# A change to a kernel

A Trainium2 kernel in raw Bass. Each change is traced through the code before it is run; then its result is given, and at the end why.

## The inputs

From the reference program:

~~~python
D_MODEL = 1024
BATCH = 1
SEQ = 512
DEPTH = 2
GRID_W = 64
CTX_LEN = 256
N_MIXERS = 2
NORM_EPS = 1e-6
MLA_HEADS = 8
QK_NOPE = 128
QK_ROPE = 64
V_DIM = 128
Q_LORA = 256
KV_LORA = 128
MLA_WIDTH = MLA_HEADS * V_DIM
MLA_IN_WIDTH = Q_LORA + KV_LORA + QK_ROPE + MLA_WIDTH
ROPE_AXIS_DIM = QK_ROPE // 2
ROPE_THETA = 10000.0
Q_BLOCK = 128
FOURIER_WIDTH = D_MODEL
FOURIER_GROUPS = 8
FOURIER_GROUP_DIM = FOURIER_WIDTH // FOURIER_GROUPS
N_MLA_LAYERS = (DEPTH + 1) // 2
N_FOURIER_LAYERS = DEPTH // 2
ADA_STD = 0.5 * D_MODEL ** -0.5
DEPTH_2 = 1
MOBA_HEADS = 8
MOBA_HEAD_DIM = 64
MOBA_BLOCK = 256
MOBA_TOPK = 3
MOBA_Q_CHUNK = 32
GLA_HEADS = 4
GLA_DK = D_MODEL // 2 // GLA_HEADS
GLA_DV = D_MODEL // GLA_HEADS
GLA_GATE_RANK = 16
GLA_GATE_TAU = 16.0
GLA_CHUNK = 64
T5_BUCKETS = 32
T5_MAX_DIST = 128
D_FF = 4 * D_MODEL
EPS = 1e-6
MOBA_WIDTH = MOBA_HEADS * MOBA_HEAD_DIM
GLA_K_WIDTH = GLA_HEADS * GLA_DK
GLA_V_WIDTH = GLA_HEADS * GLA_DV
D_IN = sum(IN_SPLIT_SIZES)
def setup_inputs(seed=0):
    out = dict(first_inputs(seed))
    for name, value in second_inputs(seed + 1).items():
        if name != "x":
            out[name + "_2"] = value
    return out
def setup_inputs(seed=0):
    import zlib
    import numpy as np
    out = dict(_drawn_inputs(seed))
    spreads = {}
    factors = {'ctx': 7.263,
     'norm_g': 8.0,
     'b_ada': 3.451,
     'mla_g_qa': 8.0,
     'mla_g_kva': 8.0,
     'moba_q_norm_g_2': 8.0,
     'moba_k_norm_g_2': 8.0,
     'gla_gate_bias_2': 4.037,
     'gla_out_norm_g_2': 3.493,
     't5_bias_2': 3.232}
    for name, (base, spread) in spreads.items():
        noise = np.random.default_rng([zlib.crc32(name.encode()), seed]).standard_normal(out[name].shape)
        drawn = base * np.exp(spread * noise) if base else spread * noise
        out[name] = jnp.asarray(drawn.astype(out[name].dtype))
    for name, factor in factors.items():
        out[name] = (out[name] * factor).astype(out[name].dtype)
    return out
~~~

## The kernel

This version passes the check below. Parts that the changes do not touch are left out, as marked.

~~~python
import math
from contextlib import ExitStack
import numpy as np
import concourse.bass as bass
from concourse import mybir
P = 128
T = 512
TC = 256
TK = T + TC
D = 1024
KC = D // P
TT = T // P
EPS = 1e-6
NEG = -1e30
HEADS = 8
# ... lines 16 to 23 left out
MH = 8
MD = 64
BUCKETS = 32
MAX_DIST = 128
TOEP = T + P
GH = 4
DK = 128
DV = 256
RANK = 16
# ... lines 33 to 40 stand in the diff
for _n, _r in VECS:
    ROW[_n] = sum(r for _, r in VECS[:len(ROW)])
NROWS = sum(r for _, r in VECS)
def shape_constants():
    out = {}
    out["identity"] = np.eye(P, dtype=np.float32)
    pick = np.zeros((P, 224), np.float32)
# ... lines 48 to 85 left out
        self.sem, self.base, self.k = sem, 0, 0
# ... lines 87 to 95 left out
def build(nc, d):
# ... lines 97 to 101 left out
    with ctx:
        KB = 1024
        BASE = 16512
        def at(name, kb, shape, dt=f32):
            return nc.alloc_sbuf_tensor_at(name, shape, dt, offset=BASE + int(kb * KB))
        def sem(name):
            return ctx.enter_context(nc.semaphore(name))
        HT = at("residual", 0, [P, KC, T])
        UH = at("u_hi", 16, [P, KC, T], f32r)
        UL = at("u_lo", 32, [P, KC, T], f32r)
        RAW = at("w_raw", 48, [P, 2, KC * P])
        WH = at("w_hi", 56, [P, 4, KC * P], f32r)
        WL = at("w_lo", 72, [P, 4, KC * P], f32r)
        YH = at("y_hi", 88, [P, KC, T], f32r)
        YL = at("y_lo", 104, [P, KC, T], f32r)
        SG = at("gated", 120, [P, KC, T])
# ... lines 118 to 120 left out
        ONES = at("ones", 153, [P, P])
        COLS = at("cols", 153.5, [P, P])
        ADAL = [at(f"ada_lat{n}", 154 + 0.125 * n, [P, 24]) for n in range(2)]
        ADAC = at("ada_ctx", 154.25, [P, 16])
        MULL = [at(f"mul_lat{n}", 154.375 + 0.0625 * n, [P, KC]) for n in range(2)]
        MULC = at("mul_ctx", 154.5, [P, KC])
        CACT = at("c_act", 154.5625, [P, KC, 2])
        RSC = at("row_rstd", 154.6875, [P, 8])
        NMAX = at("neg_max", 154.75, [P, 4])
        PSUM_ = at("prob_sum", 154.8125, [P, 4])
        EPST = at("eps", 154.875, [P, 1])
# ... lines 132 to 136 left out
        SQ = at("squares", 160, [P, 2, T])
        E = at("stage", 164, [P, 2, T])
# ... lines 139 to 186 left out
        LWR = at("low_raw", 176, [P, KC, P])
        LWH, LWL = at("low_hi", 180, [P, KC, P], f32r), at("low_lo", 184, [P, KC, P], f32r)
        GLO = at("g_low", 188, [RANK, T])
        GUP = at("gate_up", 190, [RANK, T])
        MN = at("log_decay", 192, [P, GH, T])
        RST = at("chunk_starts", 202, [P, T])
        BT = at("decay_sum", 96, [P, GH, T])
        GQK = at("gqk", 168, [P, 4, T])
        SALL = at("states", 176, [P, NCH - 1, DV])
        SH, SL = at("states_hi", 183, [P, NCH - 1, DV], f32r), at("states_lo", 190, [P, NCH - 1, DV], f32r)
        KDH, KDL = at("kdec_hi", 197, [P, TT, DK], f32r), at("kdec_lo", 199, [P, TT, DK], f32r)
        AMH, AML = at("attn_hi", 201, [P, T], f32r), at("attn_lo", 203, [P, T], f32r)
# ... lines 199 to 205 stand in the diff
            return PB[:, b * T + o:b * T + o + n]
        def kv_bank(c):
            return bank(4 + 2 * (c % 2) + c // 4, DV, (c // 2) % 2 * DV)
        def f(ap):
            return ap.bitcast(f32)
        raw_full = [sem(f"raw_full{s}") for s in range(2)]
        hi_done = sem("w_hi_done")
        lo_done = sem("w_lo_done")
        tile_done = sem("tile_done")
# ... lines 215 to 249 left out
        o_mm, o_e, o_hi, o_lo = sem("pv_mm"), sem("o_gated"), sem("o_hi"), sem("o_lo")
# ... lines 251 to 267 left out
        M0 = TT * HEADS
        gm_s, bm_e = sem("gate_moba"), sem("branch_moba")
        s_low = sem("low_loaded")
        l_hi, l_lo, l_mm, l_cp, l_up = sem("low_hi_done"), sem("low_lo_done"), sem("low_mm"), sem("low_copied"), sem("gate_up_mm")
        l_abs, l_min, l_ln, b_done = sem("gate_abs"), sem("gate_min"), sem("gate_log"), sem("decay_done")
        g_raw, gv_hi, gv_lo = sem("gqk_copied"), sem("gv_hi_done"), sem("gv_lo_done")
        g_ex, g_e, g_hi, g_lo = sem("exp_done"), sem("qk_decayed"), sem("qk_hi_done"), sem("qk_lo_done")
        kd_d, kd_x, kd_e, kd_t = sem("kdec_exponent"), sem("kdec_exp"), sem("kdec_done"), sem("kdec_turned")
        kd_hi, kd_lo = sem("kdec_hi_done"), sem("kdec_lo_done")
# ... lines 277 to 283 stand in the diff
        toep = nc.dram_tensor("bias_scratch", (MH, P, TOEP), f32)
        OUT = at("out_rows", 16, [P, TT, D])
        block = ctx.enter_context(nc.Block())
        def raw_count(t0, i, j, per=4):
            return 16 * (t0 // 2 + j // 2 + 1) + (0 if i is None else 8 * per * i)
        def tile_no(t0, i, j, per=4):
            return t0 + j if i is None else per * i + (t0 + j)
# ... lines 291 to 300 left out
        def _(sp):
# ... lines 302 to 318 left out
            def load_tile(t0, i, j, src, k, per=4):
                if t0 or j >= 2:
                    sp.wait_ge(lo_done, tile_no(t0 - 1, i, j, per))
                sp.dma_start(RAW[:, j % 2, :].rearrange("p (k n) -> p k n", k=k), src.rearrange("(k p) n -> p k n", p=P))\
                    .then_inc(raw_full[j % 2], 16)
            def load(t0, n, w, c0):
                if n == 1:
                    for j in range(4):
                        load_tile(t0, None, j, w[:, c0 + j * P:c0 + (j + 1) * P], KC)
                else:
                    with sp.Fori(0, n) as i:
                        for j in range(4):
                            load_tile(t0, i, j, w[:, bass.ds(4 * P * i + (c0 + j * P), P)], KC)
# ... lines 332 to 339 left out
            sp.dma_start(toep.ap(), BROW[:].unsqueeze(1).to_broadcast([MH, P, TOEP])).then_inc(bias_out, 16)
# ... lines 341 to 346 left out
            for r in range(8):
                if r >= 2:
                    sp.wait_ge(ada_used, r - 1)
                if r == 3:
                    gate_tile(2)
                    gate_tile(3)
                    sp.wait_ge(tile_done, 4)
# ... lines 354 to 356 left out
            def head_weights(i):
                for j in range(4):
                    sp.wait_ge(lo_done, tile_no(HD - 1, i, j))
# ... lines 360 to 369 left out
            sp.wait_ge(o_lo, HEADS)
# ... lines 371 to 377 left out
            mw, kw, vw = MH * MD, GH * DK, GH * DV
            sp.wait_ge(f_lo, KC)
            sp.wait_ge(bias_out, 16)
            sp.dma_start(BIAS[:], bass.AP(toep, P - 1, [[TOEP - 1, P], [P * TOEP, MH], [1, T]])).then_inc(s_bias, 16)
            load(MV, 1, w, 2 * mw)
            with sp.Fori(0, 2) as i:
                for j in range(4):
                    load_tile(MQ, i, j, w[:, bass.ds(2 * P * i + (mw * (j // 2) + P * (j % 2)), P)], KC, 8)
                for j in range(4):
                    load_tile(MQ + 4, i, j, w[:, bass.ds(4 * P * i + (3 * mw + 2 * kw + vw + RANK + vw + P * j), P)], KC, 8)
            for j in range(4):
                load_tile(BM, None, j, d["w_branch_moba_2"][:, 2 * P * j:2 * P * (j + 1)], 4)
            sp.wait_ge(o_lo, HEADS + MH)
            sp.dma_start(CMASK[:], d["chunk_causal"]).then_inc(s_mask, 16)
            low = 3 * mw + 2 * kw + vw
            sp.dma_start(LWR[:], w[:, low:low + P].rearrange("(k p) n -> p k n", p=P)).then_inc(s_low, 16)
# ... lines 394 to 403 stand in the diff
            def quarter(i):
                for b in range(8):
                    c = slice(D * 3 + P * b, D * 3 + P * (b + 1)) if i is None else bass.ds(D * i + P * b, P)
                    load_tile(FF + 48 * (i is None) + (b // 4) * 4, i, b % 4, d["w_up_2"][:, c], KC, 16)
                for b in range(8):
                    r = slice(D * 3, D * 4) if i is None else bass.ds(D * i, D)
                    load_tile(FF + 48 * (i is None) + 8 + (b // 4) * 4, i, b % 4, d["w_down_2"][r, P * b:P * (b + 1)], KC, 16)
# ... lines 411 to 417 left out
            sp.wait_ge(out_s, 16 * TT)
        @block.gpsimd
        def _(pool):
            def split_lo(t0, i, j, per=4):
                pool.wait_ge(hi_done, tile_no(t0 + 1, i, j, per))
                pool.tensor_tensor(WL[:, j, :], RAW[:, j % 2, :], f(WH[:, j, :]), ALU.subtract).then_inc(lo_done, 1)
# ... lines 424 to 427 left out
            def add_square(n, c, slot):
                pool.wait_ge(norm["sq"], so_far(n, "sq") + c + 1)
                pool.wait_ge(norm["acc"], so_far(n, "acc") + c + 2)
                pool.tensor_tensor(ACC[:], ACC[:], SQ[:, slot, :], ALU.add).then_inc(norm["acc"], 1)
# ... lines 432 to 467 left out
            for j in range(4):
                pool.wait_ge(v_lo, j + 1)
                split_lo(MQ, None, j)
            with pool.Fori(0, 2) as i:
                for j in range(4):
                    split_lo(MQ + 4, i, j, 8)
                pool.wait_ge(q_lo, 4 * i + 4)
                for n in range(2):
                    for dst, src in ((VSH, VH), (VSL, VL)):
                        pool.tensor_copy(dst[:, n, :, :], f(src[:, :, bass.ds(2 * P * i + n * P, P)])).then_inc(vs_done, 1)
                for j in range(4):
                    split_lo(MQ + 8, i, j, 8)
            for j in range(4):
# ... lines 481 to 494 stand in the diff
                    split_lo(BG + 4, i, j)
            pool.wait_ge(norm["rstd"], so_far(2, "rstd") + 1)
            clear_sum(3)
            with pool.Fori(0, 2) as i:
                for j in range(4):
                    c = 4 * i + j
                    add_square(3, c, j % 2)
                    pool.wait_ge(norm["h"], so_far(3, "h") + c + 1)
                    split_lo(WO + 4, i, j)
            def quarter(i):
                t0 = FF + 48 * (i is None)
# ... lines 506 to 514 left out
        def _(act):
            def split_hi(t0, i, j, per=4):
                act.wait_ge(raw_full[j % 2], raw_count(t0, i, j, per))
                act.activation(WH[:, j, :], RAW[:, j % 2, :], ACT.Copy).then_inc(hi_done, 1)
            act.wait_ge(cols_done, 1)
            for n in range(2):
                act.activation(CACT[:, :, n], COLS[:, 8 * n:8 * n + 8], ACT.Silu).then_inc(cact_done, 1)
# ... lines 522 to 527 left out
            for m in range(TC // P):
                act.wait_ge(row_ss, TT + m)
                act.activation(JUNK[:], CTOK[:, m, :], ACT.Square, accum_out=RSC[:, TT + m:TT + m + 1]).then_inc(row_ss, 1)
            act.wait_ge(row_ss, 6)
            act.wait_ge(ones_set, 3)
            act.activation(RSC[:, 0:6], RSC[:, 0:6], ACT.Sqrt, scale=1.0 / D, bias=EPST[:]).then_inc(row_ss, 1)
# ... lines 534 to 541 left out
            for n in range(2 * KC):
                c, lat = n % KC, n < KC
                act.wait_ge(u0_e, n + 1)
                act.activation(UH[:, c, :] if lat else UCH[:, c, :], E[:, n % 2, 0:T if lat else TC], ACT.Copy).then_inc(u0_hi, 1)
            for j in range(4):
                act.wait_ge(tile_done, j + 1)
                if j < 2:
                    act.activation(CQ[:, j, :], bank(j), ACT.Copy).then_inc(a_raw, 1)
                    act.activation(SQ[:, j, :], bank(j), ACT.Square).then_inc(a_sq, 1)
# ... lines 551 to 577 left out
            with act.Fori(0, 2) as i:
# ... lines 579 to 597 left out
                def exps(j, q):
                    n = 16 * i + (4 * j + q)
                    act.wait_ge(s_max, n + 1)
                    act.activation(PA[:, q % 2, :], PB[:, (4 + 2 * (q % 2)) * T:(4 + 2 * (q % 2)) * T + TK], ACT.Exp, scale=MLA_SCALE,
                                   bias=NMAX[:, q % 2:q % 2 + 1], accum_out=PSUM_[:, q % 2:q % 2 + 1]).then_inc(s_exp, 1)
# ... lines 603 to 705 left out
            def u_hi(n):
                for c in range(KC):
                    act.wait_ge(norm["e"], so_far(n, "e") + c + 1)
                    act.activation(UH[:, c, :], E[:, c % 2, :], ACT.Copy).then_inc(norm["hi"], 1)
            u_hi(2)
            for m in range(TT):
                act.wait_ge(tile_done, MV + m + 1)
# ... lines 713 to 715 left out
            with act.Fori(0, 2) as i:
                def gate(j, b):
                    act.wait_ge(tile_done, tile_no(MQ + 5, i, j, 8))
                    act.activation(MX[:, 4 * i + j, :], bank(b), ACT.Copy).then_inc(gm_s, 1)
                    split_hi(MQ + 8, i, j, 8)
                act.wait_ge(o_lo, 4 * i + HEADS)
                for j in range(4):
                    act.wait_ge(tile_done, tile_no(MQ + 1, i, j, 8))
                    if j >= 2:
                        act.wait_ge(q_ss, 4 * i + (j - 1))
                    act.activation(SQ[:, j % 2, :], bank(j), ACT.Square).then_inc(q_sq, 1)
                    split_hi(MQ + 4, i, j, 8)
                act.wait_ge(q_ss, 4 * i + 4)
                act.activation(RROW[:], bank(4), ACT.Sqrt, scale=1.0 / MD, bias=EPST[:]).then_inc(q_rt, 1)
                gate(0, 6)
                for j in range(4):
                    act.wait_ge(q_e, 4 * i + (j + 1))
                    act.activation(QKH[:, j, :], E[:, j % 2, :], ACT.Copy).then_inc(q_hi, 1)
# ... lines 734 to 743 left out
                def output(m):
                    rows = slice(MD * (m % 2), MD * (m % 2 + 1))
                    act.wait_ge(o_mm, 4 * i + (HEADS + m + 1))
                    act.activation(YH[rows, 2 * i + m // 2, :], bank(m % 2)[rows, :], ACT.Copy).then_inc(o_hi, 1)
# ... lines 748 to 758 left out
                    turned(m, 2)
                    if m < 3:
                        exps(m + 1, 1)
                    turned(m, 3)
                    if m % 2 == 0:
                        gate(2 + m // 2, 2 + m // 2)
# ... lines 765 to 777 stand in the diff
                act.activation(BT[:, h, :], bank(h), ACT.Abs, bias=COLS[:, gb + h:gb + h + 1]).then_inc(l_abs, 1)
            act.wait_ge(l_abs, GH)
# ... lines 780 to 829 stand in the diff
                    c = 4 * i + j
                    act.wait_ge(tile_done, tile_no(BG + 1, i, j))
                    split_hi(BG + 4, i, j)
                    act.wait_ge(x_e, c + 1)
                    act.activation(UH[:, c, :], E[:, j % 2, :], ACT.Copy).then_inc(x_hi, 1)
            square_steps(3, WO)
            root(3, 4)
            u_hi(3)
            def quarter(i):
                t0 = FF + 48 * (i is None)
                at8 = lambda k: 24 + k if i is None else 8 * i + k
                for b in range(8):
                    j = b % 4
                    act.wait_ge(tile_done, tile_no(t0 + (b // 4) * 4 + 1, i, j, 16))
                    if b >= 2:
                        act.wait_ge(f_ylo, at8(b - 1))
                    act.activation(E[:, b % 2, :], bank(j), ACT.Relu).then_inc(f_r, 1)
                    split_hi(t0 + (b // 4) * 4 + 4, i, j, 16)
                    act.wait_ge(f_r, at8(b + 1))
                    act.activation(YH[:, b, :], E[:, b % 2, :], ACT.Square).then_inc(f_sq, 1)
                act.wait_ge(f_ylo, at8(8))
                for b in range(8 if i is not None else 4):
                    j = b % 4
                    act.wait_ge(tile_done, tile_no(t0 + 8 + (b // 4) * 4 + 1, i, j, 16))
# ... lines 854 to 861 left out
        def _(v):
            steps = Steps(link_s)
            def link(ins):
                ins.then_inc(link_s, 1)
                steps.k += 1
                v.wait_ge(link_s, steps.now())
            v.memset(ONES[:], 1.0).then_inc(ones_set, 1)
            v.memset(EPST[:], EPS).then_inc(ones_set, 1)
            v.memset(RSC[:], 0.0).then_inc(ones_set, 1)
            v.wait_ge(cols_t, 1)
            v.tensor_copy(COLS[:, 0:NROWS], bank(7, NROWS)).then_inc(cols_done, 1)
# ... lines 873 to 877 left out
            for m in range(TT):
                v.tensor_scalar(XTOK[:, m, :], XTOK[:, m, :], RSC[:, m:m + 1], None, ALU.mult).then_inc(x_scaled, 1)
            for m in range(TC // P):
                v.tensor_scalar(CTOK[:, m, :], CTOK[:, m, :], RSC[:, TT + m:TT + m + 1], None, ALU.mult).then_inc(x_scaled, 1)
            v.wait_ge(bias_mm, 1)
            v.wait_ge(s_t5, 48)
            v.tensor_tensor(BROW[:], PB[0:MH, 4 * T:4 * T + TOEP], MROW[:], ALU.add).then_inc(bias_row, 1)
# ... lines 885 to 892 left out
            for n in range(2 * KC + 1):
                if n < 2 * KC:
                    c, lat = n % KC, n < KC
                    mul, add = (MULL[0], ADAL[0]) if lat else (MULC, ADAC)
# ... lines 897 to 914 left out
            def modulation(r):
# ... lines 916 to 920 left out
                for k in range(1, KC):
                    ins = v.scalar_tensor_tensor(acc, w[:, k, :], CACT[:, k, 0:1], acc, ALU.mult, ALU.add)
# ... lines 923 to 948 left out
            with v.Fori(0, 2) as i:
# ... lines 950 to 965 left out
                def scale(j, q):
# ... lines 967 to 1113 left out
            with v.Fori(0, 2) as i:
# ... lines 1115 to 1117 left out
                def normed(j):
                    v.wait_ge(q_sp, 4 * i + (j + 1))
                    if j >= 2:
                        v.wait_ge(q_lo, 4 * i + (j - 1))
                    v.tensor_scalar(E[:, j % 2, :], bank(j), QGAIN[:] if j < 2 else COLS[:, ROW["k_norm"]:ROW["k_norm"] + 1], None, ALU.mult)\
                        .then_inc(q_g, 1)
                    v.wait_ge(q_g, 4 * i + (j + 1))
                    v.tensor_tensor(E[:, j % 2, :], bank(5 - j % 2), E[:, j % 2, :], ALU.mult).then_inc(q_e, 1)
                def low(j):
                    v.wait_ge(q_hi, 4 * i + (j + 1))
                    v.tensor_tensor(QKL[:, j, :], E[:, j % 2, :], f(QKH[:, j, :]), ALU.subtract).then_inc(q_lo, 1)
# ... lines 1129 to 1141 left out
                def scale(m, q):
# ... lines 1143 to 1145 left out
                    v.tensor_scalar(MP[:, x, 0:w], MP[:, x, 0:w], NMAX[:, x:x + 1], None, ALU.mult).then_inc(s_scaled, 1)
                def turned(m, q):
                    v.wait_ge(t_hi, 16 * i + (M0 + 4 * m + q + 1))
                    s = slice(q * P, (q + 1) * P)
                    v.tensor_tensor(MTL[:, 0:q + 1, s], bank(6 + q % 2, (q + 1) * P).rearrange("p (k n) -> p k n", n=P),
                                    f(MTH[:, 0:q + 1, s]), ALU.subtract).then_inc(t_lo, 1)
                def output(m):
                    rows = slice(MD * (m % 2), MD * (m % 2 + 1))
                    v.wait_ge(o_hi, 4 * i + (HEADS + m + 1))
                    v.tensor_tensor(YL[rows, 2 * i + m // 2, :], bank(m % 2)[rows, :], f(YH[rows, 2 * i + m // 2, :]), ALU.subtract)\
                        .then_inc(o_lo, 1)
# ... lines 1157 to 1159 left out
                for m in range(4):
# ... lines 1161 to 1166 left out
                    scale(m, 2)
                    turned(m, 1)
                    if m < 3:
                        top(m + 1, 0)
                    scale(m, 3)
                    turned(m, 2)
                    if m < 3:
                        top(m + 1, 1)
                        scale(m + 1, 0)
# ... lines 1176 to 1188 stand in the diff
            gb = ROW["gate_bias"]
            for h in range(GH):
                v.wait_ge(l_up, h + 1)
                v.tensor_scalar(MN[:, h, :], bank(h), COLS[:, gb + h:gb + h + 1], 0.0, ALU.add, ALU.min).then_inc(l_min, 1)
            v.wait_ge(l_ln, 1)
            v.wait_ge(l_min, GH)
            link(v.tensor_tensor(MN[:], MN[:], BT[:], ALU.subtract))
            for h in range(GH):
                v.tensor_tensor_scan(BT[:, h, :], RST[:], MN[:, h, :], 0.0, ALU.mult, ALU.add).then_inc(b_done, 1)
# ... lines 1198 to 1222 stand in the diff
                                      CMASK[:].unsqueeze(1).to_broadcast([P, TT, P]),
                                      bank(0).rearrange("p (k n) -> p k n", n=P)).then_inc(am_f, 1)
                    v.wait_ge(am_hi, n + 1)
# ... lines 1226 to 1262 stand in the diff
            steps.leave(2)
            with v.Fori(0, 2) as i:
                for j in range(4):
                    c = 4 * i + j
                    v.wait_ge(tile_done, tile_no(WO + 1, i, j))
                    v.tensor_tensor(HT[:, c, :], bank(j), HT[:, c, :], ALU.add).then_inc(norm["h"], 1)
            u_split(3, ROW["norm2"])
            def quarter(i):
                t0 = FF + 48 * (i is None)
                at8 = lambda k: 24 + k if i is None else 8 * i + k
                for b in range(8):
# ... lines 1274 to 1276 left out
                    v.tensor_tensor(YL[:, b, :], SQ[:, b % 2, :], f(YH[:, b, :]), ALU.subtract).then_inc(f_ylo, 1)
                for b in range(8):
                    v.wait_ge(tile_done, tile_no(t0 + 8 + (b // 4) * 4 + 1, i, b % 4, 16))
                    v.tensor_tensor(HT[:, b, :], bank(b % 4), HT[:, b, :], ALU.add).then_inc(f_h, 1)
# ... lines 1281 to 1286 left out
        def _(pe):
            def three(out, ah, al, bh, bl, first, last):
                pe.matmul(out, ah, bh, start=first, stop=False)
                pe.matmul(out, ah, bl, start=False, stop=False)
                return pe.matmul(out, al, bh, start=False, stop=last)
            def wsl(w, j, k):
                return w[:, j, k * P:(k + 1) * P]
            def product(t, j, xh, xl, n=KC, ready=None, before=0):
                pe.wait_ge(lo_done, t + 1)
                for k in range(n):
                    if ready is not None:
                        pe.wait_ge(ready, before + (k + 1))
                    mm = three(bank(j), wsl(WH, j, k), wsl(WL, j, k), xh[:, k, :], xl[:, k, :], k == 0, k == n - 1)
                mm.then_inc(tile_done, 1)
            def linear(t0, xh, xl, ready=None, before=0):
                with pe.Fori(0, 2) as i:
                    for j in range(4):
                        product(tile_no(t0, i, j), j, xh, xl, ready=ready if j == 0 else None, before=before)
# ... lines 1305 to 1309 left out
            pe.matmul(PB[0:MH, 5 * T:5 * T + P], T5[:], HOT[:, T:TOEP], start=True, stop=True).then_inc(bias_mm, 1)
# ... lines 1311 to 1505 left out
            def rows_product(t0, m, b, ready=None, before=0):
                s = slice(m * P, (m + 1) * P)
                out = bank(b).rearrange("p (a n) -> p a n", n=P)
                for k in range(KC):
                    if ready is not None:
                        pe.wait_ge(ready, before + k + 1)
                    mm = three(out, UH[:, k, s], UL[:, k, s], WH[:, :, k * P:(k + 1) * P], WL[:, :, k * P:(k + 1) * P],
                               k == 0, k == KC - 1)
                mm.then_inc(tile_done, 1)
# ... lines 1515 to 1517 left out
            with pe.Fori(0, 2) as i:
# ... lines 1519 to 1526 left out
                def gate(j, b):
# ... lines 1528 to 1530 left out
                    mm.then_inc(tile_done, 1)
                pe.wait_ge(o_lo, 4 * i + HEADS)
# ... lines 1533 to 1570 left out
                for m in range(4):
# ... lines 1572 to 1577 left out
                    if m < 3:
                        scores(m + 1, 0)
                    turn(m, 2)
                    if m < 3:
                        scores(m + 1, 1)
                    turn(m, 3)
# ... lines 1584 to 1630 stand in the diff
                        rows = slice(CH * (c % 2), CH * (c % 2 + 1))
                        vals = slice(hh * DV, (hh + 1) * DV)
# ... lines 1633 to 1660 stand in the diff
            def quarter(i):
                t0 = FF + 48 * (i is None)
                for b in range(8):
                    product(tile_no(t0 + (b // 4) * 4, i, b % 4, 16), b % 4, UH, UL, ready=norm["lo"] if b == 0 else None, before=so_far(3, "lo"))
                for b in range(8):
                    product(tile_no(t0 + 8 + (b // 4) * 4, i, b % 4, 16), b % 4, YH, YL, ready=f_ylo if b == 0 else None,
# ... lines 1667 to 1707 left out
~~~

## The check

Each version is built for the chip and then run in the instruction-level simulator with its race detector on. The run must end, and the outputs must be finite and agree with the reference within bounds. A version can fail by a data race, a semaphore race, a deadlock, NaN or inf, wrong values, a read of memory that it has not written, or a refusal by the build. The simulator fills memory that was never written with NaN and refuses most reads of bytes that still belong to an earlier tile.

## Change 1, to the kernel above

~~~diff
--- before.py
+++ after.py
@@ -33,8 +33,8 @@
 TAU = 16.0
 CH = 64
 NCH = T // CH
-A0, G1, HD, MO, FG, FZ, FO, MV, MQ, BM, GK, GO, GG, BG, WO, FF = (
-    0, 4, 12, 20, 28, 36, 44, 52, 56, 72, 76, 92, 100, 108, 116, 124)
+A0, G1, HD, MO, FG, FZ, FO, MV, MQ, BM, GK, GG, BG, WO, FF = (
+    0, 4, 12, 20, 28, 36, 44, 52, 56, 72, 76, 100, 108, 116, 124)
 VECS = [("c", 8), ("c_ctx", 8), ("norm_g", 16), ("b_ada", 48), ("final_g", 8), ("norm1", 8), ("norm2", 8),
         ("g_qa", 2), ("g_kva", 1), ("gate_bias", 4), ("out_norm", 2), ("q_norm", 1), ("k_norm", 1)]
 ROW = {}
@@ -199,7 +199,10 @@
         AMF = at("attn", 205, [P, T])
         EB, EN = at("exp_decay", 156, [P, T]), at("exp_growth", 158, [P, T])
         GVH, GVL = at("gv_hi", 88, [P, TT, T], f32r), at("gv_lo", 104, [P, TT, T], f32r)
-        QDH, QDL = at("qdec_hi", 112, [P, T], f32r), at("qdec_lo", 114, [P, T], f32r)
+        QDH = [at("qdec_hi0", 112, [P, T], f32r), at("qdec_hi1", 168, [P, T], f32r)]
+        QDL = [at("qdec_lo0", 114, [P, T], f32r), at("qdec_lo1", 172, [P, T], f32r)]
+        DEC = at("chunk_decay", 154.6875, [P, 2, NCH])
+        GSIG = at("gate_gla_sb", 168, [P, KC, T])
         KIH, KIL = at("kinv_hi", 116, [P, T], f32r), at("kinv_lo", 118, [P, T], f32r)
         PB = ctx.enter_context(nc.psum_tensor("psum", [P, 8 * T], f32))
         def bank(b, n=T, o=0):
@@ -277,7 +280,7 @@
         at_mm, am_f, am_hi, am_lo = sem("attn_mm"), sem("attn_masked"), sem("attn_hi_done"), sem("attn_lo_done")
         kv_mm, st_f, st_hi, st_lo = sem("kv_mm"), sem("states_done"), sem("states_hi_done"), sem("states_lo_done")
         go_mm, go_sq, go_ss, go_rt, on_done = sem("gla_o_mm"), sem("gla_o_sq"), sem("gla_o_sums"), sem("gla_o_sqrt"), sem("gla_o_normed")
-        y_s, y_e, y_hi, y_lo = sem("g_out_silu"), sem("g_out_gated"), sem("gy_hi_done"), sem("gy_lo_done")
+        g_si, y_s, y_e, y_hi, y_lo = sem("g_out_silu"), sem("g_out_copied"), sem("g_out_gated"), sem("gy_hi_done"), sem("gy_lo_done")
         gg_s = sem("gate_gla")
         x_e, x_hi, x_lo = sem("mixed_e"), sem("mixed_hi"), sem("mixed_lo")
         f_r, f_sq, f_ylo, f_h = sem("relu_done"), sem("relu_sq_hi"), sem("relu_sq_lo"), sem("ff_added")
@@ -394,10 +397,11 @@
             sp.dma_start(GUP[:], d["gla_gate_up_2"]).then_inc(s_low, 16)
             with sp.Fori(0, 2) as i:
                 for j in range(4):
-                    load_tile(GK, i, j, w[:, bass.ds(2 * P * i + (3 * mw + kw * (j // 2) + P * (j % 2)), P)], KC, 8)
-                for j in range(4):
-                    load_tile(GK + 4, i, j, w[:, bass.ds(2 * DV * i + (3 * mw + 2 * kw + P * j), P)], KC, 8)
-            load(GO, 2, w, low + RANK)
+                    load_tile(GK, i, j, w[:, bass.ds(2 * P * i + (3 * mw + kw * (j // 2) + P * (j % 2)), P)], KC, 12)
+                for j in range(4):
+                    load_tile(GK + 4, i, j, w[:, bass.ds(2 * DV * i + (3 * mw + 2 * kw + P * j), P)], KC, 12)
+                for j in range(4):
+                    load_tile(GK + 8, i, j, w[:, bass.ds(2 * DV * i + (low + RANK + P * j), P)], KC, 12)
             load(GG, 2, w, low + RANK + vw + D)
             load(BG, 2, d["w_branch_gla_2"], 0)
             load(WO, 2, d["w_out_2"], 0)
@@ -481,14 +485,12 @@
                 pool.wait_ge(bm_e, j + 1)
                 split_lo(GK, None, j)
             with pool.Fori(0, 2) as i:
-                for j in range(4):
-                    split_lo(GK + 4, i, j, 8)
-                for j in range(4):
-                    split_lo(GK + 8, i, j, 8)
-            for t0 in (GO, GG):
-                with pool.Fori(0, 2) as i:
+                for t0 in (GK + 4, GK + 8, GK + 12):
                     for j in range(4):
-                        split_lo(t0 + 4, i, j)
+                        split_lo(t0, i, j, 12)
+            with pool.Fori(0, 2) as i:
+                for j in range(4):
+                    split_lo(GG + 4, i, j)
             with pool.Fori(0, 2) as i:
                 for j in range(4):
                     pool.wait_ge(x_e, 4 * i + (j + 1))
@@ -765,13 +767,14 @@
                 output(3)
             for c in range(KC):
                 act.activation(MX[:, c, :], MX[:, c, :], ACT.Sigmoid).then_inc(gm_s, 1)
+            act.wait_ge(s_low, 32)
+            act.activation(LWH[:], LWR[:], ACT.Copy).then_inc(l_hi, 1)
             for j in range(4):
                 act.wait_ge(tile_done, BM + j + 1)
                 split_hi(GK, None, j)
-            act.wait_ge(s_low, 32)
-            act.activation(LWH[:], LWR[:], ACT.Copy).then_inc(l_hi, 1)
-            act.wait_ge(l_mm, 1)
-            act.activation(GLO[:], bank(4)[0:RANK, :], ACT.Copy).then_inc(l_cp, 1)
+                if j == 1:
+                    act.wait_ge(l_mm, 1)
+                    act.activation(GLO[:], bank(7)[0:RANK, :], ACT.Copy).then_inc(l_cp, 1)
             gb = ROW["gate_bias"]
             for h in range(GH):
                 act.wait_ge(l_min, h + 1)
@@ -780,50 +783,80 @@
             act.activation(BT[:], BT[:], ACT.Exp, scale=-1.0).then_inc(l_abs, 1)
             act.wait_ge(l_abs, GH + 1)
             act.activation(BT[:], BT[:], ACT.Ln, bias=1.0).then_inc(l_ln, 1)
-            act.wait_ge(b_done, GH)
             with act.Fori(0, 2) as i:
                 for j in range(4):
-                    act.wait_ge(tile_done, tile_no(GK + 1, i, j, 8))
+                    act.wait_ge(tile_done, tile_no(GK + 1, i, j, 12))
                     act.activation(GQK[:, j, :], bank(j), ACT.Copy).then_inc(g_raw, 1)
-                    split_hi(GK + 4, i, j, 8)
-                for m in range(TT):
-                    act.wait_ge(tile_done, tile_no(GK + 5, i, m, 8))
-                    act.activation(GVH[:, m, :], bank(4 + m), ACT.Copy).then_inc(gv_hi, 1)
-                for j in range(4):
-                    split_hi(GK + 8, i, j, 8)
-                for hh in range(2):
+                    split_hi(GK + 4, i, j, 12)
+                def decays(hh):
                     n = 2 * i + hh
                     act.activation(EB[:], BT[:, n, :], ACT.Exp, scale=1.0 / TAU).then_inc(g_ex, 1)
                     act.activation(EN[:], BT[:, n, :], ACT.Exp, scale=-1.0 / TAU).then_inc(g_ex, 1)
+                    act.activation(DEC[:, hh, :].unsqueeze(2), BT[:, n, :].rearrange("p (n c) -> p n c", c=CH)[:, :, CH - 1:CH],
+                                   ACT.Exp, scale=1.0 / TAU).then_inc(g_ex, 1)
+                def operands(hh):
+                    n = 2 * i + hh
                     act.wait_ge(g_e, 4 * i + (2 * hh + 1))
-                    act.activation(QDH[:], E[:, 0, :], ACT.Copy).then_inc(g_hi, 1)
+                    act.activation(QDH[hh][:], E[:, 0, :], ACT.Copy).then_inc(g_hi, 1)
                     act.wait_ge(g_e, 4 * i + (2 * hh + 2))
+                    if hh:
+                        act.wait_ge(at_mm, n)
                     act.activation(KIH[:], E[:, 1, :], ACT.Copy).then_inc(g_hi, 1)
                     act.wait_ge(kd_d, n + 1)
                     act.activation(SQ[:, 0, :], SQ[:, 0, :], ACT.Exp, scale=1.0 / TAU).then_inc(kd_x, 1)
+                def attention(hh):
+                    n = 2 * i + hh
                     act.wait_ge(am_f, n + 1)
                     act.activation(AMH[:], AMF[:], ACT.Copy).then_inc(am_hi, 1)
                     act.wait_ge(kd_t, n + 1)
                     act.activation(KDH[:], bank(1).rearrange("p (k n) -> p k n", n=P), ACT.Copy).then_inc(kd_hi, 1)
-                    act.wait_ge(st_f, n + 1)
+                def states(hh):
+                    act.wait_ge(st_f, 2 * i + (hh + 1))
                     act.activation(SH[:], SALL[:], ACT.Copy).then_inc(st_hi, 1)
+                def squares(hh):
                     for x in range(2):
                         act.wait_ge(go_mm, 4 * i + (2 * hh + x + 1))
                         act.activation(SQ[:, x, :], bank(2 + x), ACT.Square).then_inc(go_sq, 1)
+                def out_gate(j, b):
+                    act.wait_ge(tile_done, tile_no(GK + 9, i, j, 12))
+                    act.activation(SG[:, 4 * i + j, :], bank(b), ACT.Copy).then_inc(y_s, 1)
+                    split_hi(GK + 12, i, j, 12)
+                def root_silu(hh):
+                    n = 2 * i + hh
                     act.wait_ge(go_ss, n + 1)
-                    act.activation(E[:, 0, :], bank(0), ACT.Sqrt, scale=1.0 / DV, bias=EPST[:]).then_inc(go_rt, 1)
+                    if hh:
+                        act.wait_ge(y_e, 4 * i + 2)
+                    act.activation(E[:, 0, :], bank(4 if hh else 1), ACT.Sqrt, scale=1.0 / DV, bias=EPST[:]).then_inc(go_rt, 1)
+                    act.activation(SG[:, bass.ds(4 * i + 2 * hh, 2), :], SG[:, bass.ds(4 * i + 2 * hh, 2), :], ACT.Silu).then_inc(g_si, 1)
+                act.wait_ge(b_done, GH)
+                decays(0)
+                operands(0)
+                for m in range(TT):
+                    act.wait_ge(tile_done, tile_no(GK + 5, i, m, 12))
+                    act.activation(GVH[:, m, :], bank(4 + m), ACT.Copy).then_inc(gv_hi, 1)
+                for j in range(4):
+                    split_hi(GK + 8, i, j, 12)
+                attention(0)
+                decays(1)
+                operands(1)
+                out_gate(0, 2)
+                states(0)
+                out_gate(1, 0)
+                attention(1)
+                squares(0)
+                out_gate(2, 0)
+                root_silu(0)
+                states(1)
+                out_gate(3, 0)
+                squares(1)
+                root_silu(1)
+            for c in range(KC):
+                act.wait_ge(y_e, c + 1)
+                act.activation(YH[:, c, :], SG[:, c, :], ACT.Copy).then_inc(y_hi, 1)
             with act.Fori(0, 2) as i:
                 for j in range(4):
-                    c = 4 * i + j
-                    act.wait_ge(tile_done, tile_no(GO + 1, i, j))
-                    act.activation(E[:, j % 2, :], bank(j), ACT.Silu).then_inc(y_s, 1)
-                    split_hi(GO + 4, i, j)
-                    act.wait_ge(y_e, c + 1)
-                    act.activation(YH[:, c, :], SQ[:, j % 2, :], ACT.Copy).then_inc(y_hi, 1)
-            with act.Fori(0, 2) as i:
-                for j in range(4):
                     act.wait_ge(tile_done, tile_no(GG + 1, i, j))
-                    act.activation(SG[:, 4 * i + j, :], bank(j), ACT.Sigmoid).then_inc(gg_s, 1)
+                    act.activation(GSIG[:, 4 * i + j, :], bank(j), ACT.Sigmoid).then_inc(gg_s, 1)
                     split_hi(GG + 4, i, j)
             with act.Fori(0, 2) as i:
                 for j in range(4):
@@ -1176,13 +1209,13 @@
                     turned(m, 3)
                 output(3)
             steps.leave(2)
+            v.wait_ge(l_hi, 1)
+            v.tensor_tensor(LWL[:], LWR[:], f(LWH[:]), ALU.subtract).then_inc(l_lo, 1)
             for j in range(4):
                 v.wait_ge(tile_done, BM + j + 1)
                 v.wait_ge(gm_s, KC + 2 * j + 2)
                 v.tensor_tensor(MX[:, 2 * j, :], MX[:, 2 * j, :], bank(j), ALU.mult)
                 v.tensor_tensor(MX[:, 2 * j + 1, :], MX[:, 2 * j + 1, :], bank(4 + j), ALU.mult).then_inc(bm_e, 1)
-            v.wait_ge(l_hi, 1)
-            v.tensor_tensor(LWL[:], LWR[:], f(LWH[:]), ALU.subtract).then_inc(l_lo, 1)
             link(v.memset(RST[:], 1.0))
             link(v.memset(RST[:].rearrange("p (n c) -> p n c", c=CH)[:, :, 0:1], 0.0))
             v.memset(AMF[:], 0.0).then_inc(on_done, 1)
@@ -1198,25 +1231,23 @@
             v.wait_ge(s_mask, 16)
             with v.Fori(0, 2) as i:
                 steps.loop(i, 2 * 7)
-                for m in range(TT):
-                    v.wait_ge(gv_hi, 4 * i + (m + 1))
-                    v.tensor_tensor(GVL[:, m, :], bank(4 + m), f(GVH[:, m, :]), ALU.subtract).then_inc(gv_lo, 1)
-                for hh in range(2):
+                def operands(hh):
                     n = 2 * i + hh
-                    v.wait_ge(g_raw, 4 * i + 4)
-                    v.wait_ge(g_ex, 4 * i + (2 * hh + 1))
+                    v.wait_ge(g_ex, 6 * i + (3 * hh + 1))
                     v.scalar_tensor_tensor(E[:, 0, :], GQK[:, hh, :], DK ** -0.5, EB[:], ALU.mult, ALU.mult).then_inc(g_e, 1)
-                    v.wait_ge(g_ex, 4 * i + (2 * hh + 2))
+                    v.wait_ge(g_ex, 6 * i + (3 * hh + 2))
                     v.tensor_tensor(E[:, 1, :], GQK[:, 2 + hh, :], EN[:], ALU.mult).then_inc(g_e, 1)
                     b3 = BT[:, n, :].rearrange("p (n c) -> p n c", c=CH)
                     v.tensor_tensor(SQ[:, 0, :].rearrange("p (n c) -> p n c", c=CH), b3[:, :, CH - 1:CH].to_broadcast([P, NCH, CH]), b3,
                                     ALU.subtract).then_inc(kd_d, 1)
                     v.wait_ge(g_hi, 4 * i + (2 * hh + 1))
-                    v.tensor_tensor(QDL[:], E[:, 0, :], f(QDH[:]), ALU.subtract).then_inc(g_lo, 1)
+                    v.tensor_tensor(QDL[hh][:], E[:, 0, :], f(QDH[hh][:]), ALU.subtract).then_inc(g_lo, 1)
                     v.wait_ge(g_hi, 4 * i + (2 * hh + 2))
                     v.tensor_tensor(KIL[:], E[:, 1, :], f(KIH[:]), ALU.subtract).then_inc(g_lo, 1)
                     v.wait_ge(kd_x, n + 1)
                     v.tensor_tensor(SQ[:, 1, :], GQK[:, 2 + hh, :], SQ[:, 0, :], ALU.mult).then_inc(kd_e, 1)
+                def attention(hh):
+                    n = 2 * i + hh
                     v.wait_ge(at_mm, n + 1)
                     v.tensor_copy(DUMMY[:, 0:1], EPST[:])
                     v.copy_predicated(AMF[:].rearrange("p (k n) -> p k n", n=P),
@@ -1226,37 +1257,56 @@
                     v.tensor_tensor(AML[:], AMF[:], f(AMH[:]), ALU.subtract).then_inc(am_lo, 1)
                     v.wait_ge(kd_hi, n + 1)
                     v.tensor_tensor(KDL[:], bank(1).rearrange("p (k n) -> p k n", n=P), f(KDH[:]), ALU.subtract).then_inc(kd_lo, 1)
+                def states(hh):
+                    n = 2 * i + hh
                     v.wait_ge(kv_mm, n + 1)
                     ins = v.tensor_copy(SALL[:, 0, :], kv_bank(0))
                     for c in range(1, NCH - 1):
                         link(ins)
-                        ins = v.scalar_tensor_tensor(SALL[:, c, :], SALL[:, c - 1, :], EB[:, CH * c + CH - 1:CH * c + CH],
-                                                     kv_bank(c), ALU.mult, ALU.add)
+                        ins = v.scalar_tensor_tensor(SALL[:, c, :], SALL[:, c - 1, :], DEC[:, hh, c:c + 1], kv_bank(c), ALU.mult, ALU.add)
                     ins.then_inc(st_f, 1)
-                    v.wait_ge(st_hi, n + 1)
+                def states_lo(hh):
+                    v.wait_ge(st_hi, 2 * i + (hh + 1))
                     v.tensor_tensor(SL[:], SALL[:], f(SH[:]), ALU.subtract).then_inc(st_lo, 1)
+                def normed(hh):
+                    n = 2 * i + hh
                     v.wait_ge(go_rt, n + 1)
                     link(v.reciprocal(E[:, 0, :], E[:, 0, :]))
                     og = ROW["out_norm"]
-                    v.scalar_tensor_tensor(SG[:, 4 * i + 2 * hh, :], bank(2), COLS[:, og:og + 1], E[:, 0, :], ALU.mult, ALU.mult)
-                    v.scalar_tensor_tensor(SG[:, 4 * i + 2 * hh + 1, :], bank(3), COLS[:, og + 1:og + 2], E[:, 0, :], ALU.mult, ALU.mult)\
-                        .then_inc(on_done, 1)
-                    v.wait_ge(on_done, n + 2)
+                    tmp = (E[:, 1, :], E[:, 0, :])
+                    for x in range(2):
+                        v.scalar_tensor_tensor(tmp[x], bank(2 + x), COLS[:, og + x:og + x + 1], E[:, 0, :], ALU.mult, ALU.mult).then_inc(on_done, 1)
+                    v.wait_ge(on_done, 4 * i + (2 * hh + 3))
+                    v.wait_ge(g_si, n + 1)
+                    for x in range(2):
+                        c = 4 * i + 2 * hh + x
+                        v.tensor_tensor(SG[:, c, :], SG[:, c, :], tmp[x], ALU.mult).then_inc(y_e, 1)
+                v.wait_ge(g_raw, 4 * i + 4)
+                operands(0)
+                for m in range(TT):
+                    v.wait_ge(gv_hi, 4 * i + (m + 1))
+                    v.tensor_tensor(GVL[:, m, :], bank(4 + m), f(GVH[:, m, :]), ALU.subtract).then_inc(gv_lo, 1)
+                attention(0)
+                operands(1)
+                states(0)
+                states_lo(0)
+                attention(1)
+                states(1)
+                normed(0)
+                states_lo(1)
+                normed(1)
+                v.wait_ge(y_e, 4 * i + 4)
             steps.leave(2)
-            with v.Fori(0, 2) as i:
-                for j in range(4):
-                    c = 4 * i + j
-                    v.wait_ge(y_s, c + 1)
-                    v.tensor_tensor(SQ[:, j % 2, :], E[:, j % 2, :], SG[:, c, :], ALU.mult).then_inc(y_e, 1)
-                    v.wait_ge(y_hi, c + 1)
-                    v.tensor_tensor(YL[:, c, :], SQ[:, j % 2, :], f(YH[:, c, :]), ALU.subtract).then_inc(y_lo, 1)
+            for c in range(KC):
+                v.wait_ge(y_hi, c + 1)
+                v.tensor_tensor(YL[:, c, :], SG[:, c, :], f(YH[:, c, :]), ALU.subtract).then_inc(y_lo, 1)
             with v.Fori(0, 2) as i:
                 steps.loop(i, 4)
                 for j in range(4):
                     c = 4 * i + j
                     v.wait_ge(tile_done, tile_no(BG + 1, i, j))
                     v.wait_ge(gg_s, c + 1)
-                    link(v.tensor_tensor(E[:, j % 2, :], bank(j), SG[:, c, :], ALU.mult))
+                    link(v.tensor_tensor(E[:, j % 2, :], bank(j), GSIG[:, c, :], ALU.mult))
                     v.tensor_tensor(E[:, j % 2, :], E[:, j % 2, :], MX[:, c, :], ALU.add).then_inc(x_e, 1)
                     v.wait_ge(x_hi, c + 1)
                     v.tensor_tensor(UL[:, c, :], E[:, j % 2, :], f(UH[:, c, :]), ALU.subtract).then_inc(x_lo, 1)
@@ -1584,47 +1634,45 @@
                     if m % 2 == 0:
                         gate(2 + m // 2, 2 + m // 2)
                 output(3)
-            for j in range(4):
+            def branch(j):
                 pe.wait_ge(lo_done, BM + j + 1)
-                if j == 0:
-                    pe.wait_ge(o_lo, HEADS + MH)
                 for o in range(2):
                     for k in range(4):
                         s = slice(2 * P * k + P * o, 2 * P * k + P * (o + 1))
                         mm = three(bank(4 * o + j), WH[:, j, s], WL[:, j, s], YH[:, k, :], YL[:, k, :], k == 0, k == 3)
                 mm.then_inc(tile_done, 1)
+            pe.wait_ge(o_lo, HEADS + MH)
+            branch(0)
+            branch(1)
             pe.wait_ge(l_lo, 1)
-            pe.wait_ge(bm_e, 4)
             for k in range(KC):
-                mm = three(bank(4), LWH[:, k, :], LWL[:, k, :], UH[:, k, :], UL[:, k, :], k == 0, k == KC - 1)
+                mm = three(bank(7), LWH[:, k, :], LWL[:, k, :], UH[:, k, :], UL[:, k, :], k == 0, k == KC - 1)
             mm.then_inc(l_mm, 1)
+            branch(2)
             pe.wait_ge(s_low, 32)
             pe.wait_ge(l_cp, 1)
+            branch(3)
             for h in range(GH):
+                pe.wait_ge(bm_e, h + 1)
                 pe.matmul(bank(h), GUP[:, h * DK:(h + 1) * DK], GLO[:], start=True, stop=True).then_inc(l_up, 1)
-            pe.wait_ge(l_min, GH)
-            pe.wait_ge(l_ln, 1)
+            pe.wait_ge(l_abs, GH)
             with pe.Fori(0, 2) as i:
-                pe.wait_ge(on_done, 2 * i + 1)
-                for j in range(4):
-                    product(tile_no(GK, i, j, 8), j, UH, UL)
-                pe.wait_ge(lo_done, tile_no(GK + 8, i, 0, 8))
-                for m in range(TT):
-                    rows_product(GK + 4, m, 4 + m)
-                for hh in range(2):
+                def attention(hh):
                     n = 2 * i + hh
-                    pe.wait_ge(g_lo, 4 * i + (2 * hh + 2))
-                    if hh == 1:
-                        pe.wait_ge(go_rt, n)
-                    for k in range(TT):
-                        s = slice(k * P, (k + 1) * P)
-                        mm = three(bank(0, P, k * P), KIH[:, s], KIL[:, s], QDH[:, s], QDL[:, s], True, True)
-                    mm.then_inc(at_mm, 1)
+                    if hh == 0:
+                        pe.wait_ge(g_lo, 4 * i + 2)
                     pe.wait_ge(kd_e, n + 1)
                     for k in range(TT):
                         mm = pe.transpose(bank(1, P, k * P), SQ[:, 1, k * P:(k + 1) * P], IDENT[:])
                     mm.then_inc(kd_t, 1)
-                    pe.wait_ge(kd_lo, n + 1)
+                    if hh:
+                        pe.wait_ge(y_s, 4 * i + 2)
+                    for k in range(TT):
+                        s = slice(k * P, (k + 1) * P)
+                        mm = three(bank(0, P, k * P), KIH[:, s], KIL[:, s], QDH[hh][:, s], QDL[hh][:, s], True, True)
+                    mm.then_inc(at_mm, 1)
+                def kv(hh):
+                    pe.wait_ge(kd_lo, 2 * i + (hh + 1))
                     if hh == 0:
                         pe.wait_ge(gv_lo, 4 * i + 4)
                     for c in range(NCH - 1):
@@ -1633,28 +1681,64 @@
                         mm = three(kv_bank(c), KDH[rows, c // 2, :], KDL[rows, c // 2, :],
                                    GVH[rows, c // 2, vals], GVL[rows, c // 2, vals], True, True)
                     mm.then_inc(kv_mm, 1)
+                def inside(hh):
+                    n = 2 * i + hh
                     pe.wait_ge(am_lo, n + 1)
-                    if hh == 1:
-                        pe.wait_ge(on_done, n + 1)
+                    if hh:
+                        pe.wait_ge(on_done, 4 * i + 3)
+                    else:
+                        pe.wait_ge(y_s, 4 * i + 1)
                     for x in range(2):
                         for k in range(TT):
                             vals = slice(hh * DV + x * P, hh * DV + (x + 1) * P)
                             s = slice(k * P, (k + 1) * P)
                             three(bank(2 + x, P, k * P), GVH[:, k, vals], GVL[:, k, vals], AMH[:, s], AML[:, s], k == 0, False)
-                    pe.wait_ge(st_lo, n + 1)
+                def across(hh):
+                    pe.wait_ge(st_lo, 2 * i + (hh + 1))
                     for x in range(2):
                         for c in range(1, NCH):
                             s, vals = slice(c * CH, (c + 1) * CH), slice(x * P, (x + 1) * P)
-                            mm = three(bank(2 + x, CH, c * CH), SH[:, c - 1, vals], SL[:, c - 1, vals], QDH[:, s], QDL[:, s],
+                            mm = three(bank(2 + x, CH, c * CH), SH[:, c - 1, vals], SL[:, c - 1, vals], QDH[hh][:, s], QDL[hh][:, s],
                                        False, c == NCH - 1)
                         mm.then_inc(go_mm, 1)
+                def sums_out(hh):
                     for x in range(2):
                         pe.wait_ge(go_sq, 4 * i + (2 * hh + x + 1))
-                        mm = pe.matmul(bank(0), ONES[:], SQ[:, x, :], start=x == 0, stop=x == 1)
+                        mm = pe.matmul(bank(4 if hh else 1), ONES[:], SQ[:, x, :], start=x == 0, stop=x == 1)
                     mm.then_inc(go_ss, 1)
-            pe.wait_ge(on_done, GH + 1)
-            linear(GO, UH, UL)
-            linear(GG, UH, UL)
+                def out_gate(j, b):
+                    pe.wait_ge(lo_done, tile_no(GK + 9, i, j, 12))
+                    if j == 3:
+                        pe.wait_ge(y_s, 4 * i + 3)
+                    for k in range(KC):
+                        mm = three(bank(b), wsl(WH, j, k), wsl(WL, j, k), UH[:, k, :], UL[:, k, :], k == 0, k == KC - 1)
+                    mm.then_inc(tile_done, 1)
+                for j in range(4):
+                    if j == 2:
+                        pe.wait_ge(on_done, 4 * i + 1)
+                    product(tile_no(GK, i, j, 12), j, UH, UL)
+                pe.wait_ge(lo_done, tile_no(GK + 8, i, 0, 12))
+                for m in range(TT):
+                    rows_product(GK + 4, m, 4 + m)
+                attention(0)
+                out_gate(0, 2)
+                kv(0)
+                inside(0)
+                out_gate(1, 0)
+                attention(1)
+                across(0)
+                kv(1)
+                out_gate(2, 0)
+                sums_out(0)
+                out_gate(3, 0)
+                inside(1)
+                across(1)
+                sums_out(1)
+            with pe.Fori(0, 2) as i:
+                for j in range(4):
+                    if j == 2:
+                        pe.wait_ge(on_done, 2 * GH + 1)
+                    product(tile_no(GG, i, j), j, UH, UL)
             linear(BG, YH, YL, ready=y_lo)
             linear(WO, UH, UL, ready=x_lo)
             sums(3, 4)
~~~

### Trace

Step 1, the hunks in order.
- Tile constants: GO goes; GK spans 76 to 99 with 12 tiles per trip, and GG stays 100.
- Buffers: QDH and QDL become pairs, the second pair at 168 and 172; DEC at 154.6875; GSIG at 168.
- Semaphores: `g_si` is added and `y_s` now means "copied".
- SP: the GO loads join the GK loop with per=12.
- Pool: three `split_lo` groups per trip, then GG+4.
- ACT: LWH moves before the BM waits; the low product comes from bank 7; GLA is reordered; Silu runs in place in SG; YH copies follow the loop.
- DVE: LWL moves up; GLA is reordered; gating moves into `normed`.
- PE: `branch` is split around the low product; GLA is interleaved with `out_gate`; sums use banks 1 and 4.

Step 2, tile counts. Trip 0 loads 76-79, 80-83, 84-87; trip 1 loads 88-99. `raw_count` adds 8*12=96 per trip, which is 6 loads per slot of 16, right for 12 tiles over two slots. ACT's `split_hi` covers GK+4, GK+8, GK+12; in trip 1 the last is 100-103, the first GG tiles. The pool's three groups match, then `split_lo(GG + 4)` gives 104-111. PE increments `tile_done` by 4+4+4 per trip. The counts agree.

Step 3, space. DEC is 2*8*4=64 bytes and ends at 154.75, where NMAX starts. It covers RSC, whose printed uses are early; later uses, if any, are in left-out lines. GQK is 168-176, so QDH[1] lies on GQK[0] and QDL[1] on GQK[2]. Could head 0 lose an operand? QDH[1] is written after `g_e >= 4*i+3`, an increment by a later DVE instruction than head 0's reads of GQK[0] and GQK[2]. QDL[1] is written by DVE after its wait `g_hi >= 4*i+3`, which ACT raises only behind `g_e >= 4*i+3`, so it follows DVE's own reads too. Head 1 uses GQK[1] and [3]. In trip 1, ACT rewrites GQK only after `tile_done` of a product that PE issues behind across(1), and the Trainium skill's tensor engine page says matmuls finish in program order.

Step 4, the low part. LWH is now written before ACT's waits for the branch products, but `s_low >= 32` follows SP's `wait_ge(o_lo, HEADS + MH)`, so attention is finished. Both s_low DMAs make up the 32, so no part sum meets it. The low product enters bank 7 before branch(3) does, and `pe.wait_ge(l_cp, 1)` precedes branch(3). ACT at j=1 waits `l_mm`, which PE reaches after branch(1) and `l_lo`; DVE gives LWL before any BM wait. No cycle arises. The gate-up matmul into bank h waits `bm_e >= h+1`, after DVE read that bank.

Step 5, removed waits. PE no longer waits `l_ln`, but waits `l_abs >= GH`: the Abs reads of banks 0-3 come after `l_min`, so both readers are done. ACT's `b_done` wait moves behind the GQK copies; 168-176 meets neither MN (192-200), RST (202) nor BT (96). KDH and AMH, which do meet MN and RST, come after it.

Step 6, banks 0 and 1 in one trip. Attention(0) fills bank 0; DVE reads it; `out_gate(1, 0)` follows inside(0), which waited `am_lo`. Attention(1) waits `y_s >= 4*i+2`. `out_gate(2, 0)` follows kv(1), whose `kd_lo` DVE issues after `am_f`. `out_gate(3, 0)` waits `y_s >= 4*i+3`. Bank 1: the head 1 transposes follow kv(0)'s `kd_lo`; sums_out(0) follows kv(1)'s. Its Sqrt read ends before on_done 4*i+3, which inside(1) waits for. Bank 0 at trip 1: y_s 4 has no wait of its own, yet sums_out(1) waits `go_sq` from a later ACT instruction, and that queue is strict FIFO.

Step 7, banks 2 to 7. out_gate(0,2) in bank 2 is drained before inside(0) by `y_s >= 4*i+1`. Inside(0) restarts the bank with k==0; nothing between it and across(0) touches banks 2 or 3, so the has_written bits hold. on_done is 1 from AMF, 3 after normed(0), 5 after normed(1), then 7 and 9. PE waits 1 and 5 at j==2, 3 and 7 in inside(1), and 9 in GG: all match. kv(1) overwrites banks 4-7 after across(0)'s `st_lo`, behind states(0). sums_out(1) takes bank 4 after `st_lo` of head 1; its Sqrt reader precedes on_done 5, awaited before the next rows_product.

Step 8, same-engine reads on ACT. Does the in-place Silu see the finished copy? For head 0, `go_ss` follows PE's wait on `y_s >= 4*i+2`. For head 1, SG[4i+3] is covered through squares(1), go_sq, go_ss. The chain is indirect, but it closes. DVE then waits `g_si >= n+1`.

Step 9, DEC and EB. g_ex rises by 6 per trip; DVE waits 6i+3hh+1 and +2, never +3. DEC is nonetheless finished before kd_hi, an ACT increment issued later, and states(hh) follows kv_mm, which follows kd_lo and kd_hi. Decays(1) overwrites EB and EN after operands(0) waited for both g_e. DEC[:, hh, c:c+1] is a [P,1] fp32 scalar, legal.

Step 10, SQ, E, KIH, AMH, SH. squares(0) overwrites SQ after ACT's kd_t for head 1. KIH for head 1 waits `at_mm >= n`. AMH for head 1 follows at_mm of attention(1), issued behind inside(0). SH for head 1 follows kv_mm of kv(1), behind across(0). E[:,0] for the second Sqrt waits `y_e >= 4*i+2`, after both uses of tmp. In normed, tmp[0] is E[:,1], so E[:,0] survives for x=1. Links: 6 in states plus 1 in normed, times two, is 14.

Step 11, progress. DVE reaches states(0) after operands(1), which needs ACT's operands(1), which needs only at_mm of head 0. PE attention(1) needs out_gate(1) copied; ACT copies it after states(0), which needs kv(0), already issued. Inside(1) needs normed(0), which needs sums_out(0) and states(1), both earlier on PE. root_silu(1) needs y_e from normed(0). No cycle.

Step 12, the tail. YH overlaps GVH and BT, YL overlaps GVL, QDH[0], QDL[0], KIH and KIL; ACT begins after go_ss 4, when PE is finished with those it reads (BT is read by ACT and DVE). YH waits `y_e >= c+1`, YL `y_hi >= c+1`. GSIG lies over SALL and part of SH; ACT writes it after the same point, and DVE's SL preceded `st_lo`. BG waits y_lo 1 to 8.

Step 13, weighing. No fault was found. The riskiest new access is the in-place Silu on SG[4i+3], closed by `pe.wait_ge(go_sq, ...)` through go_ss; next is QDH[1] over GQK[0], closed by `act.wait_ge(g_e, 4 * i + (2 * hh + 1))`. The left-out uses of RSC stay as the small doubt. The forecast is a pass.

Verdict before the run: it passes the check (chance of passing: 87 in 100).

### Result

The version passed the check.

## Why change 1 passed

A near version failed with a data race:

~~~text
RaceCondition: Single-core race (core 0)
WRITE(exp_growth_170) without proper synchronization with prior op READ(exp_growth_170) which is DVE instruction #762, but this WRITE is only synchronized with DVE instructions through #760.
Prior Instruction I-5323 : DVE TensorTensor out=[dt.float32@gated_57_set:R[DVE_tmp_5328][[4096, 128], [1, 512]]] in=[dt.float32@gated_57_set:R[DVE_tmp_5328][[4096, 128], [1, 512]], dt.float32@exp_growth_170_set:[[512, 128], [1, 512]]] op=AluOpType.mult  update:S[g_out_gated]++1
[cut]
~~~

From that version to this one:

~~~diff
--- before.py
+++ after.py
@@ -825,4 +825,6 @@
                     n = 2 * i + hh
                     act.wait_ge(go_ss, n + 1)
+                    if hh:
+                        act.wait_ge(y_e, 4 * i + 2)
                     act.activation(E[:, 0, :], bank(4 if hh else 1), ACT.Sqrt, scale=1.0 / DV, bias=EPST[:]).then_inc(go_rt, 1)
                     act.activation(SG[:, bass.ds(4 * i + 2 * hh, 2), :], SG[:, bass.ds(4 * i + 2 * hh, 2), :], ACT.Silu).then_inc(g_si, 1)
@@ -1272,5 +1274,5 @@
                     link(v.reciprocal(E[:, 0, :], E[:, 0, :]))
                     og = ROW["out_norm"]
-                    tmp = (E[:, 1, :], EN[:])
+                    tmp = (E[:, 1, :], E[:, 0, :])
                     for x in range(2):
                         v.scalar_tensor_tensor(tmp[x], bank(2 + x), COLS[:, og + x:og + x + 1], E[:, 0, :], ALU.mult, ALU.mult).then_inc(on_done, 1)
~~~

The weak place is the scratch row for the second half in `normed`, which gating reads last. The near version kept it in `EN[:]`. Its message names a DVE multiply that reads `exp_growth_170` and increments `g_out_gated`, as DVE #762, while the WRITE is ordered only through DVE #760.

The writer is not printed. It is likely ACT's `EN` Exp in the next trip's `decays(0)`. ACT got there through `on_done >= 5`, which PE awaits before its j == 2 product. That count covers the two `scalar_tensor_tensor` (the second likely #760) but not the two gating multiplies after them.

Here `tmp` is `(E[:, 1, :], E[:, 0, :])`, so EN has no such late reader. The hazard moves to E[:, 0], which ACT's second Sqrt rewrites. `act.wait_ge(y_e, 4 * i + 2)` holds that Sqrt until both gating multiplies of head 0 are done. The following trip's E rows are first written by DVE itself, after `v.wait_ge(y_e, 4 * i + 4)`. The wait makes no cycle: `normed(0)` needs the first Sqrt and Silu and `states(1)`, all ahead of it. The deciding rule, a write must be ordered after the last read, comes from the message.

On a chip. No chip run of this version is shown, and a pass in the simulator leaves that open.

The trace in hindsight. The forecast was right. Step 10 names `y_e >= 4*i+2` as what holds the second Sqrt until both uses of tmp are over, exactly the added line. Step 11 has two loose phrases. ACT's `operands(1)` needs more than `at_mm`: it also waits on `g_e` and `kd_d`, which DVE gives in its own `operands(1)` before it waits on `g_hi`. And `states(1)` runs on DVE; what is earlier on PE is `kv(1)`, which feeds it. Recounted: links 6 + 1 per head, 14 per trip; `on_done` 1, 3, 5, 7, 9; `g_ex` 6 per trip; DEC 64 bytes, ending at 154.75.

Left unsaid: the next trip's rewrite of E by DVE, closed by `v.wait_ge(y_e, 4 * i + 4)`, and that `tmp[1]` is written in place over E[:, 0]. Step 13 ranked Silu and QDH[1] first, while the near version broke at the scratch row. Step 3's doubt about RSC rested on left-out lines; the pass settles it for the simulator only.

To carry over. When a loop borrows a buffer as scratch, find the other engine's next write of it, in the next trip too, and check that its wait counts the scratch's last read and not merely the write that filled it.
